# A change to a kernel

A Trainium2 kernel in raw Bass. Each change is traced through the code before it is run; then its result is given, and at the end why.

## The inputs

From the reference program:

~~~python
D_MODEL = 2048
BATCH = 1
SEQ = 256
DEPTH = 1
ATT_HEADS = 16
ATT_KV_HEADS = 2
HEAD_DIM = 64
ATT_WIDTH = ATT_HEADS * HEAD_DIM
KV_WIDTH = ATT_KV_HEADS * HEAD_DIM
GROUP = ATT_HEADS // ATT_KV_HEADS
WINDOW = 128
BLOCK = 128
ROT_DIM = HEAD_DIM // 4
ROPE_THETA = 500000.0
HG_HEADS = 8
HG_EXPAND = 128
HG_HEAD_V = 128
HG_F_WIDTH = HG_HEADS * HG_EXPAND
HG_V_WIDTH = HG_HEADS * HG_HEAD_V
CHUNK = 64
N_LB = DEPTH + 1
FFN_HIDDEN = ((8 * D_MODEL // 3 + 255) // 256) * 256
N_MOD = 6
IN_COLS = ATT_WIDTH + 2 * KV_WIDTH + 2 * HG_F_WIDTH + 2 * HG_V_WIDTH + 2 * D_MODEL
EPS = 1e-6
PLE_DIM = 256
ATT_HEAD_DIM = 64
ATT_WIDTH_2 = D_MODEL // 2
ATT_HEADS_2 = ATT_WIDTH_2 // ATT_HEAD_DIM
BAND_CHUNKS = 9
MAX_REL_DIST = 256
GLA_HEADS = 4
GLA_WIDTH = D_MODEL // 2
GLA_DV = GLA_WIDTH // GLA_HEADS
GLA_KEY_WIDTH = GLA_WIDTH // 2
GLA_DK = GLA_KEY_WIDTH // GLA_HEADS
GLA_GATE_RANK = 16
GLA_GATE_TAU = 16.0
MIX_WIDTH = ATT_WIDTH_2 + GLA_WIDTH
D_FF = 5632
CONV_WIDTH = 3
def setup_inputs(seed=0):
    out = dict(first_inputs(seed))
    for name, value in second_inputs(seed + 1).items():
        if name != "x":
            out[name + "_2"] = value
    return out
def setup_inputs(seed=0):
    import zlib
    import numpy as np
    out = dict(_drawn_inputs(seed))
    spreads = {}
    factors = {'attn_sinks': 2.68,
     'hg_lower_bounds': 3.502,
     'gla_norm_w_2': 3.563,
     'b_ffn_conv_2': 4.668,
     'norm_ple_w_2': 27.221,
     'att_rel_bias_2': 3.854}
    for name, (base, spread) in spreads.items():
        noise = np.random.default_rng([zlib.crc32(name.encode()), seed]).standard_normal(out[name].shape)
        drawn = base * np.exp(spread * noise) if base else spread * noise
        out[name] = __import__('jax').numpy.asarray(drawn.astype(out[name].dtype))
    for name, factor in factors.items():
        out[name] = (out[name] * factor).astype(out[name].dtype)
    return out
~~~

## The kernel

This version passes the check below. Parts that the changes do not touch are left out, as marked.

~~~python
from contextlib import ExitStack, contextmanager
import numpy as np
import concourse.bass as bass
from concourse import mybir
from concourse.alu_op_type import AluOpType as ALU
ACT = mybir.ActivationFunctionType
AX_X = mybir.AxisListType.X
F32 = mybir.dt.float32
F32R = mybir.dt.float32r
I32 = mybir.dt.int32
P = 128
TOK = 256
TT = TOK // P
D = 2048
KD = D // P
COLS = 512
KU = 4
EPS = 1e-6
ATT_H, KV_H, HD = 16, 2, 64
ATT_W, KV_W = ATT_H * HD, KV_H * HD
HG_H, HG_D = 8, 128
HG_W = HG_H * HG_D
CHUNK = 64
FFN = 5632
ROT_HALF = HD // 8
# ... lines 26 to 37 left out
RANK = 16
# ... lines 39 to 48 left out
LEVELS = [32, 16, 8, 4, 2, 1]
INV_FREQ = np.float32(ROPE_THETA) ** (-np.arange(0, 2 * ROT_HALF, 2, dtype=np.float32)
                                      / np.float32(2 * ROT_HALF))
ROUNDER = 12582912.0
TURN_PARTS = [6.28125, int((2 * np.pi - 6.28125) * 2 ** 21) / 2 ** 21]
# ... lines 54 to 60 stand in the diff
        self.mod_units = weight_units = 0
        self.split_at = []
        def mod_unit():
            self.items.append((2 * len(self.units), "mod", self.mod_units))
            self.units.append(("mod", self.mod_units, KU, COLS))
# ... lines 66 to 76 left out
        if quarters:
# ... lines 78 to 81 left out
            groups = []
# ... lines 83 to 100 left out
        self.sums = [next(g for g in range(len(groups)) if sum(mod[:g + 1]) >= 4 * (n + 1))
                     for n in range(self.mod_units // 4)]
# ... lines 103 to 111 left out
        for j in range(len(self.units)):
            self.occ.append(per[j % 4])
            per[j % 4] += 1
        self.per = per
        plan.fill = [a + iters * b for a, b in zip(plan.fill, per)]
# ... lines 117 to 126 stand in the diff
            i, idx = i + 1, idx - len(self.halves)
        g, j, h, _ = self.halves[idx]
        at = self.split_at[j] + h
        after = self.split_turn
        if idx + 1 < len(self.halves):
            after = self.split_at[self.halves[idx + 1][1]] + self.halves[idx + 1][2]
        full = 16 * (self.fill0[j % 4] + i * self.per[j % 4] + self.occ[j] + 1)
        return (self.split0 + i * self.split_turn + at, at % 4, after - at,
                2 * (self.n0 + i * self.turn + j) + h, j % 4, h, full, self.units[j][3])
    def vector_items(self, i, idx):
        if idx >= len(self.halves):
            i, idx = i + 1, idx - len(self.halves)
        at = next(n for n, x in enumerate(self.items) if x[1:] == ("half", idx))
# ... lines 140 to 154 left out
    def done(self, i, g):
        g_, j, h, _ = self.halves[self.end[g] - 1]
        return 4 + self.split0 + i * self.split_turn + self.split_at[j] + h + 1
# ... lines 158 to 160 left out
    def freed(self, i, g):
        return self.free(i, g) + 1
class Plan:
    def __init__(self):
        self.n, self.split, self.fill, self.q, self.mod_units = 0, 0, [0] * 4, [0, 0], 0
        full = (KD, COLS)
        half = (ATT_W // P, COLS)
        self.first = Phase(self, 1, [full, full, (KD, 2 * KV_W), full], quarters=True)
        self.mix_in = Phase(self, 1, [None] * 4 + [full] * 7
                            + [full, half] * (2 * D // COLS) + [full] * (D // COLS),
                            mod=[0] * 4 + [2, 2, 2, 1, 1, 2, 2] + [0] * 4 + [2, 1] * 3
                            + [3, 1] * 3 + [4, 4, 4, 3])
        self.up1, self.down1 = [], []
        for _, n in FFN_PARTS:
            self.up1.append(Phase(self, n, [full, full]))
# ... lines 176 to 182 stand in the diff
            self.down2.append(Phase(self, 2, [(4 * n, COLS), (4 * n, COLS)]))
        self.proj = Phase(self, 1, [(2 * PLE // P, COLS)] * 2)
        self.q = [n + 1 for n in self.q]
        self.ple = Phase(self, 1, [full] * (D // COLS))
ALL_BANKS = (1, 1, 1, 1)
SIDE = {
# ... lines 189 to 208 left out
    (12, 1): [("level2", ALL_BANKS)],
    (13, 1): [("level3", ALL_BANKS)],
    (13, 2): [("level4", ALL_BANKS)],
    (15, 0): [("level5", ALL_BANKS)],
    (16, 1): [("rec0_k", ALL_BANKS)],
# ... lines 214 to 221 stand in the diff
    (25, 2): [("mod_in7", (0, 0, 0, 1))],
    (26, 0): [("merged_a", ALL_BANKS)],
# ... lines 224 to 231 left out
LEVEL_FACTORS = {(10, 2): 0, (11, 1): 1, (12, 0): 2, (13, 0): 3, (13, 1): 4, (14, 1): 5}
LEVEL_GRAM = {(11, 0): 0, (11, 2): 1, (12, 1): 2, (13, 1): 3, (13, 2): 4, (15, 0): 5}
# ... lines 234 to 240 stand in the diff
    (4, 2): [("attn1_s0", ALL_BANKS)],
    (5, 1): [("attn1_t0", ALL_BANKS)],
    (5, 2): [("attn1_s1", ALL_BANKS)],
    (6, 0): [("attn1_v0", (1, 0, 0, 0))],
    (6, 1): [("attn1_t1", ALL_BANKS)],
# ... lines 246 to 250 left out
    (9, 1): [("attn1_t3", ALL_BANKS)],
    (9, 2): [("gate", (1, 1, 0, 0))],
    (10, 0): [("attn1_v3", (1, 0, 0, 0))],
    (10, 1): [("att1", ALL_BANKS)],
    (11, 2): [("gla", (1, 1, 0, 0)), ("rec1_k", (0, 0, 1, 1))],
# ... lines 256 to 262 stand in the diff
VALUES_2 = {(6, 0): 0, (7, 0): 1, (9, 0): 2, (10, 0): 3}
def parts(phase, g):
    n = phase.end[g] - (phase.end[g - 1] if g else 0)
# ... lines 266 to 269 left out
    for at in sorted(SIDE):
# ... lines 271 to 274 left out
    for at in sorted(SIDE_2):
# ... lines 276 to 281 left out
    at, full, base, full_base = [0] * 4, [0] * 4, {}, {}
    for name, uses in bank_uses(plan):
        base[name], full_base[name] = tuple(at), tuple(full)
        at = [a + u for a, u in zip(at, uses)]
# ... lines 286 to 295 left out
def build_program(nc, a, out):
    plan = Plan()
    bank0, bank_full0 = bank_bases(plan)
    with ExitStack() as ctx:
        def sb(name, shape, dt=F32):
            return ctx.enter_context(nc.sbuf_tensor(name, shape, dt))
        sems = {}
        def sem(name):
            if name not in sems:
                sems[name] = ctx.enter_context(nc.semaphore(name))
            return sems[name]
        X0 = -(-nc.sbuf_base // 32) * 32
        x = sb("x", [P, TT, D])
        tokbuf = sb("tokbuf", [P, TT, D])
        h_hi = sb("h_hi", [P, KD, TOK], F32R)
        h_lo = sb("h_lo", [P, KD, TOK], F32R)
        raw = sb("raw", [P, 4, KU, COLS])
        w_hi = sb("w_hi", [P, 4, 2, COLS], F32R)
        w_lo = sb("w_lo", [P, 4, 2, COLS], F32R)
        GATE0 = -(-nc.sbuf_base // 32) * 32
        gate_row = sb("gate_row", [P, D])
# ... lines 317 to 327 left out
        stats = sb("stats", [P, 8, 4])
        minus_half = sb("minus_half", [P, 16])
# ... lines 330 to 421 left out
        junk_p = place("junk_p", 0, [P, D])
        proj = place("proj", 8, [P, 4, TT, COLS])
        sig_p = place("sig_p", 24, [P, 2, TT, COLS])
        out_sq = place("out_sq", 32, [P, TT, D // COLS])
        part_sq = place("part_sq", 49, [P, 2, TT, D // COLS])
        part_sq4 = place("part_sq4", 59, [P, TT, D // COLS])
        out_row = place("out_row", 48, [P, D])
        psum = [ctx.enter_context(nc.psum_tensor(f"psum{n}", [P, 2, COLS], F32)) for n in range(2)]
        bank = ctx.enter_context(nc.psum_tensor("bank", [P, 4, COLS], F32))
# ... lines 431 to 434 left out
        split_hi, split_lo, w_used = sem("split_hi"), sem("split_lo"), sem("w_used")
        psum_free = [sem("psum_free0"), sem("psum_free1")]
# ... lines 437 to 445 left out
            def __init__(self, eng, name):
                self.eng, self.sem, self.n = eng, sem(name), 0
# ... lines 448 to 536 left out
        def mod_pe(pe, ph, i, g, only=None):
# ... lines 538 to 550 left out
        def mod_dve(dve, ph, i, g, only=None):
# ... lines 552 to 581 left out
        def split_w_lo(dve, ph, i, first, last):
            for idx in range(first, last):
                m, slot, _, _, rs, h, full, ncol = ph.half(i, idx)
                for kind, turn, n, number, inc in ph.vector_items(i, idx):
                    if kind == "mod":
                        add_mod(dve, ph, turn, n, number, inc)
                        continue
                    dve.wait_ge(split_hi, m + 1)
                    nc.vector.tensor_tensor(w_lo[:, slot, :, 0:ncol],
                                            raw[:, rs, 2 * h:2 * h + 2, 0:ncol],
                                            w_hi[:, slot, :, 0:ncol].bitcast(F32),
                                            ALU.subtract).then_inc(split_lo, inc)
        def span(ph, g, final=False, part=None):
            first = (ph.end[g - 1] if g else 0) + 4
            last = ph.end[g] + 4
            if part is not None:
                first, last = first + part[0], first + part[1]
            if final:
                first, last = min(first, len(ph.halves)), min(last, len(ph.halves))
            return first, last
        def products(pe, ph, i, g, hi, lo, k_first=0, transposed=False, ready=None,
                     hidden=None, part=None):
            ps = psum[ph.pair[g]]
            start, stop = (ph.end[g - 1] if g else 0), ph.end[g]
            part = part or (0, stop - start)
            if part[0] == 0:
                pe.wait_ge(psum_free[ph.pair[g]], ph.free(i, g))
            for idx in range(start + part[0], start + part[1]):
                _, slot, inc, m, _, _, _, ncol = ph.half(i, idx)
                pe.wait_ge(split_lo, 8 + m + 1)
                if hidden and hidden[2] == 0 and idx % 2 == 0:
                    pe.wait_ge(hidden[0], hidden[1] + ph.halves[idx][3] // 4)
                if ready:
                    tile_ready(pe, ready, (k_first + ph.halves[idx][3]) // 2)
                for kk in range(2):
                    k = k_first + ph.halves[idx][3] + kk
                    first = idx == start and kk == 0
                    last = idx == stop - 1 and kk == 1
                    wh, wl = w_hi[:, slot, kk, :], w_lo[:, slot, kk, :]
                    if not transposed:
                        for t in range(TT):
                            o = ps[:, t, 0:ncol]
                            xh, xl = hi[:, k, t * P:(t + 1) * P], lo[:, k, t * P:(t + 1) * P]
                            pe.matmul(o, xh, wh[:, 0:ncol], start=first, stop=False,
                                      skip_group_check=True)
                            pe.matmul(o, xh, wl[:, 0:ncol], start=False, stop=False,
                                      skip_group_check=True)
                            mm = pe.matmul(o, xl, wh[:, 0:ncol], start=False, stop=last,
                                           skip_group_check=True)
                    else:
                        for f in range(-(-ncol // P)):
                            n = min(P, ncol - f * P)
                            o = ps[0:n, f // 2, (f % 2) * TOK:(f % 2 + 1) * TOK]
                            fh, fl = wh[:, f * P:f * P + n], wl[:, f * P:f * P + n]
                            pe.matmul(o, fh, hi[:, k, :], start=first and f % 2 == 0, stop=False,
                                      skip_group_check=True)
                            pe.matmul(o, fh, lo[:, k, :], start=False, stop=False,
                                      skip_group_check=True)
                            mm = pe.matmul(o, fl, hi[:, k, :], start=False, stop=last,
                                           skip_group_check=True)
                mm.then_inc(w_used, inc)
# ... lines 643 to 734 left out
        def transpose_pe(pe, stage, src, tiles, r=None, first=0):
            for b in range(tiles // 2):
                transpose_pair_pe(pe, stage, src, b, r, first)
        def transpose_pair_pe(pe, stage, src, b, r=None, first=0):
# ... lines 739 to 749 left out
        def normed_products(pe, ph, stage, r, transposed=False):
# ... lines 751 to 778 left out
        def split_dve(dve, stage, hi, lo, tiles, gain=None, shift=None, between=None):
# ... lines 780 to 803 left out
            for b in range(tiles // 2):
# ... lines 805 to 814 left out
                for k in range(2):
                    f = 2 * b + k
                    ins = nc.vector.scalar_tensor_tensor(
                        lo[:, f, :], bank[:, b % 4, k * TOK:(k + 1) * TOK], gain[:, f:f + 1],
                        hi[:, f, :].bitcast(F32), ALU.mult, ALU.subtract)
                ins.then_inc(bank_free[b % 4], 1)
# ... lines 821 to 826 left out
        def squares_act(act, src):
            for t in range(TT):
                if t:
                    act.wait_ge(sem("squares"), t)
                nc.scalar.activation(junk0[:], src[:, t, :], ACT.Square,
                                     accum_out=stats[:, 0, t:t + 1]).then_inc(sem("squares"), 1)
        def rms_pool(pool, chain, r):
            pool.wait_ge(sem("squares"), 2 * (r + 1))
            chain(nc.gpsimd.tensor_scalar(stats[:, r, 2:4], stats[:, r, 0:2], 1.0 / D, EPS,
                                          ALU.mult, ALU.add))
            nc.gpsimd.tensor_tensor(stats[:, r, 2:4], stats[:, r, 2:4], minus_half[:, 0:2],
                                    ALU.pow).then_inc(sem("rms"), 1)
        def normed_dve(dve, r):
            dve.wait_ge(sem("rms"), r + 1)
            for t in range(TT):
                nc.vector.tensor_scalar(diag[:, t, :], ident[:], stats[:, r, 2 + t:3 + t], None,
                                        ALU.mult).then_inc(sem("normed"), 1)
        def part_squares_act(act, r, src, sums, c):
            for t in range(TT):
                nc.scalar.activation(junk[:, t * COLS:(t + 1) * COLS], src(t), ACT.Square,
                                     accum_out=sums[:, t, c]).then_inc(sem(f"part_squares{r}"), 1)
                act.wait_ge(sem(f"part_squares{r}"), TT * PART[r] + t + 1)
            PART[r] += 1
        PART = [0] * 8
        def part_sums_dve(dve, r, sums):
            dve.wait_ge(sem(f"part_squares{r}"), TT * D // COLS)
            nc.vector.tensor_reduce(stats[:, r, 0:2], sums, AX_X, ALU.add).then_inc(sem("squares"), 2)
        def residual_dve(dve, chain, r):
            dve.wait_ge(sem("rms"), r + 1)
# ... lines 856 to 862 left out
        def residual_squares_act(act, r):
            for c in range(D // COLS):
                for t in range(TT):
                    act.wait_ge(sem("x_ready"), 8 * (r // 2) + 2 * c + t + 1)
                    part = slice(c * COLS, (c + 1) * COLS)
                    nc.scalar.activation(junk[:, t * COLS:(t + 1) * COLS], x[:, t, part], ACT.Square,
                                         accum_out=part_sq[:, 1, t, c:c + 1]
                                         ).then_inc(sem(f"part_squares{r + 1}"), 1)
                    act.wait_ge(sem(f"part_squares{r + 1}"), TT * c + t + 1)
        def scores_pe(pe, r, b, q, k, k_tile):
            for hh in range(4):
# ... lines 874 to 876 left out
                kk = k[rows_, k_tile(h), :]
                pe.wait_ge(bank_free[hh], fill(f"attn{r}_s{b}", hh))
                pe.matmul(o[:, 0:P], q[rows_, h // 2, 0:P], kk[:, 0:P], start=True, stop=False,
                          skip_group_check=True)
                mm = pe.matmul(o[:, P:3 * P], q[rows_, h // 2, P:2 * P], kk, start=False, stop=True,
                               skip_group_check=True)
# ... lines 883 to 959 left out
        REC = [(HG_H, HG_D, qs, key, kend_t, scores, vh, state, fac[0]),
# ... lines 961 to 1093 left out
        at = 0
# ... lines 1095 to 1119 left out
        def _(sp):
# ... lines 1121 to 1155 left out
            for part, (g0, n) in enumerate(FFN_PARTS):
                load_phase(sp, plan.up1[part], lambda i, g, k0, nk, ncol: cut(
                    W_fi, k0, nk, (i + g0) * COLS + g * FFN, ncol))
                if part == 0:
                    sp.wait_ge(sem("x_ready"), 8)
# ... lines 1161 to 1178 left out
            ph = plan.proj
            for j in range(2):
                sp.wait_ge(split_lo, 2 * ph.unit_number(0, j) + 2)
                sp.dma_start(raw[:, j % 4].rearrange("p (k a) c -> p k (a c)", a=2),
# ... lines 1183 to 1191 stand in the diff
        @block.scalar
        def _(act):
            for i in range(N_FIRST, N_X):
# ... lines 1195 to 1206 left out
            for q in range(4):
                if q:
                    first_h_act(act, q)
                for g in range(4):
                    split_w_hi(act, ph, 0, *first_unit(q, g))
                    if q == 3 and g > 1:
                        act.wait_ge(w_used, ph.done(0, g - 2))
# ... lines 1214 to 1239 left out
            for g in range(4, len(ph.groups)):
                for s, part in enumerate(parts(ph, g)):
# ... lines 1242 to 1258 left out
                    if part[1] == ph.end[g] - (ph.end[g - 1] if g else 0):
                        act.wait_ge(w_used, ph.done(0, g))
# ... lines 1261 to 1272 left out
                        elif g < 11:
                            nc.scalar.activation(
                                tokbuf[:, :, D // 2 + (g - 9) * COLS:D // 2 + (g - 8) * COLS],
                                ps[:], ACT.Sigmoid).then_inc(free, 1)
                        elif g < 19 and g % 2:
                            if g > 11:
                                act.wait_ge(psum_free[ph.pair[g - 1]], ph.freed(0, g - 1))
                            nc.scalar.activation(sig_a[:], ps[:], ACT.Sigmoid).then_inc(free, 1)
                        elif g < 27 and g % 2:
                            if g > 19:
                                act.wait_ge(psum_free[ph.pair[g - 1]], ph.freed(0, g - 1))
                            nc.scalar.activation(sig_b[:], ps[:], ACT.Sigmoid).then_inc(free, 1)
                        elif g > 26:
                            part_squares_act(act, 1, lambda t: ps[:, t, :], part_sq[:, 0],
                                             slice(g - 27, g - 26))
                    if at == (5, 0):
                        for b in range(4):
                            act.wait_ge(bank_full[b], filled("rope", b))
                            nc.scalar.activation(q_t[:, 2 * b:2 * b + 2, :],
                                                 bank[:, b, :].rearrange("p (k t) -> p k t", k=2),
# ... lines 1293 to 1309 left out
                    if at == (19, 0):
                        act.wait_ge(w_used, ph.done(0, 18))
# ... lines 1312 to 1358 left out
            act.wait_ge(sem("rms"), 5)
            act.dma_start(w_up_g[:], a["w_gla_gate_up_2"][0]).then_inc(sem("w_up_g_full"), 16)
            ph = plan.mix_in2
            for g in range(len(ph.groups)):
                for s, part in enumerate(parts(ph, g)):
# ... lines 1364 to 1379 left out
                    if g <= 12 and s == 2:
# ... lines 1381 to 1383 left out
                        if g < 2:
                            nc.scalar.activation(q2_t[:, 4 * g:4 * g + 4, :], flat, ACT.Copy,
                                                 scale=HD ** -0.5).then_inc(free, 1)
# ... lines 1387 to 1415 left out
                        split_act(act, "att1", att1_hi, A2 // P)
                    if at == (11, 2):
# ... lines 1418 to 1430 stand in the diff
                                             ACT.Square, accum_out=part_sq[:, 0, t, bass.ds(i * 2 + g, 1)]
                                             ).then_inc(sem("part_squares5"), 1)
                    act.wait_ge(sem("part_squares5"), 2 * (2 * i + g + 1))
            split_act(act, "norm3", h_hi, KD, gain_of("norm_ffn_w_2"), between=plan.up2[0])
            act.dma_start(p_tok[:], a["p_2"].rearrange("l b (t p) c -> p (l b t) c", p=P)
                          ).then_inc(sem("p_full"), 16)
            for part, (g0, n) in enumerate(FFN_PARTS):
                ph = plan.up2[part]
                def up2_act(i, begun=0):
                    for g in range(2):
                        split_w_hi(act, ph, i, *span(ph, g, part=(begun, 8) if g == 0 else None))
                        act.wait_ge(w_used, ph.done(i, g))
# ... lines 1443 to 1450 left out
                        if g == 0:
                            act.wait_ge(psum_free[0], ph.freed(i, 0))
# ... lines 1453 to 1472 left out
            def proj_act(n):
                act.wait_ge(w_used, plan.proj.done(0, n // 2))
                nc.scalar.activation(proj[:, n], psum[n % 2][:], ACT.Copy).then_inc(psum_free[n % 2], 1)
            act.wait_ge(psum_free[1], plan.down2[1].freed(1, 1))
# ... lines 1477 to 1485 left out
            def out_squares_act(g):
                act.wait_ge(sem("ple_added"), g + 1)
                if g:
                    act.wait_ge(sem("out_squares"), TT * g)
                for t in range(TT):
# ... lines 1491 to 1510 stand in the diff
            dve.sem_inc(split_lo, 8)
            dve.sem_inc(psum_free[0], 1)
            dve.sem_inc(psum_free[1], 1)
            for b in range(4):
                dve.sem_inc(bank_free[b], 1)
            dve.sem_inc(sem("ada_used"), 4)
# ... lines 1517 to 1523 left out
            nc.vector.tensor_copy(bias_cols[:], bank[:, 0, 0:2 * KD]).then_inc(bank_free[0], 1)
# ... lines 1525 to 1538 left out
            for g in range(4):
                split_w_lo(dve, ph, 0, *first_unit(3, g))
                if g == 1:
# ... lines 1542 to 1553 left out
                    src = 0
# ... lines 1555 to 1594 left out
            for g in range(4, len(ph.groups)):
                for s, part in enumerate(parts(ph, g)):
# ... lines 1597 to 1667 left out
                    if at == (26, 0):
                        split_dve(dve, "merged_a", h_hi, h_lo, 8)
                    if at == (26, 1):
                        split_dve(dve, "merged_b", h_hi[:, 8:, :], h_lo[:, 8:, :], 4)
                    if at == (27, 0):
                        split_dve(dve, "merged_c", h_hi[:, 12:, :], h_lo[:, 12:, :], 4)
# ... lines 1674 to 1684 stand in the diff
            residual_dve(dve, chain, 1)
            normed_dve(dve, 2)
            split_dve(dve, "norm1", h_hi, h_lo, KD, a_cols[:, 1, :], mod_cols[:, 3 * KD:4 * KD], between=plan.up1[0])
            for part, (g0, n) in enumerate(FFN_PARTS):
                ph = plan.up1[part]
                def up1_dve(i, begun=0):
                    split_w_lo(dve, ph, i, *span(ph, 0, part=(begun, 8)))
                    split_w_lo(dve, ph, i, *span(ph, 1))
                    dve.wait_ge(psum_free[0], ph.freed(i, 0))
                    dve.wait_ge(w_used, ph.done(i, 1))
# ... lines 1695 to 1703 left out
                if part == 1:
                    for g in range(2):
                        dve.wait_ge(psum_free[g], plan.down1[0].freed(1, g))
                def down1_dve(i):
                    for g in range(2):
                        if g == 0:
                            dve.wait_ge(sem("hid_lo"), g0 + n + 1)
                        last = ph.end[g] - (ph.end[g - 1] if g else 0)
# ... lines 1712 to 1743 left out
            for g in range(len(ph.groups)):
                for s, part in enumerate(parts(ph, g)):
# ... lines 1746 to 1756 left out
                    if at == (9, 2):
                        for f in range(GLA_H):
# ... lines 1759 to 1761 left out
                            ins = nc.vector.tensor_scalar(k_end[:, f, :],
# ... lines 1763 to 1803 left out
                        recurrence_states_dve(dve, 1, (2,))
                    if at == (14, 0):
# ... lines 1806 to 1812 stand in the diff
            with turns(dve, ph.iters) as i:
                for g in range(2):
# ... lines 1815 to 1821 stand in the diff
            split_dve(dve, "norm3", h_hi, h_lo, KD, gain_of("norm_ffn_w_2"), between=plan.up2[0])
            for part, (g0, n) in enumerate(FFN_PARTS):
                ph = plan.up2[part]
                def up2_dve(i, begun=0):
                    for g in range(2):
# ... lines 1827 to 1829 left out
                        for tap, back in ((1, 1), (0, 2)):
                            for f in range(4):
                                c = bass.ds((i + g0) * 4 + g * (FFN // P) + f, 1)
                                u = psum[g][:, f // 2, (f % 2) * TOK:(f % 2 + 1) * TOK - back]
                                ins = nc.vector.scalar_tensor_tensor(
                                    dst[:, f, back:], u, conv_cols[:, tap, c], dst[:, f, back:],
                                    ALU.mult, ALU.add)
                            if tap == 1:
                                ins.then_inc(sem("conv_tap1"), 1)
                                dve.wait_ge(sem("conv_tap1"), 2 * (g0 + i) + g + 1)
                        ins.then_inc(psum_free[g], 1)
# ... lines 1841 to 1847 left out
                with turns(dve, ph.iters) as i:
                    for g in range(2):
                        split_w_lo(dve, ph, i, *span(ph, g))
                        dve.wait_ge(w_used, ph.done(i, g))
                        xs = x[:, :, bass.ds(i * 2 * COLS + g * COLS, COLS)]
                        nc.vector.tensor_tensor(xs, xs, psum[g][:], ALU.add).then_inc(psum_free[g], 1)
            part_sums_dve(dve, 6, part_sq4[:])
            split_w_lo(dve, plan.proj, 0, *span(plan.proj, 0))
            normed_dve(dve, 6)
            split_w_lo(dve, plan.proj, 0, *span(plan.proj, 1))
# ... lines 1858 to 1864 stand in the diff
                part = slice(g * COLS, (g + 1) * COLS)
                xs = x[:, :, part]
                nc.vector.tensor_tensor(xs, xs, sig_p[:, g % 2], ALU.add).then_inc(sem("ple_added"), 1)
                dve.wait_ge(sem("ple_added"), g + 1)
# ... lines 1869 to 1881 stand in the diff
            pool.sem_inc(sem("hid_lo"), 1)
            pool.sem_inc(sem("hid2_lo"), 1)
            pool.sem_inc(sem("hid_ready"), 1)
# ... lines 1885 to 1899 left out
            for f in range(ROT_HALF):
                ins = nc.gpsimd.memset(invf[:, f:f + 1], float(INV_FREQ[f]))
            ins.then_inc(sem("freqs"), 1)
# ... lines 1903 to 1981 left out
            for part, (g0, n) in enumerate(FFN_PARTS):
# ... lines 1983 to 1985 left out
                with turns(pool, n) as i:
                    pool.wait_ge(psum_free[1], ph.freed(i, 1))
# ... lines 1988 to 1994 left out
            for g in (9, 10):
                pool.wait_ge(psum_free[plan.mix_in2.pair[g]], plan.mix_in2.freed(0, g))
            recurrence_pool(pool, chain, 1, gla_gain)
            rms_pool(pool, chain, 5)
            for part, (g0, n) in enumerate(FFN_PARTS):
                ph = plan.up2[part]
                if part:
                    pool.wait_ge(w_used, plan.down2[0].done(1, 1))
                with turns(pool, n) as i:
                    pool.wait_ge(psum_free[1], ph.freed(i, 1))
                    pool.wait_ge(sem("gelu"), g0 + i + 1)
                    pool.wait_ge(sem("hid2_lo"), g0 + i + 1)
                    nc.gpsimd.tensor_tensor(hid[:], act_g[:], act_u[:], ALU.mult
                                            ).then_inc(sem("hid_ready"), 1)
# ... lines 2009 to 2015 stand in the diff
            pe.wait_ge(sem("ident_ready"), 1)
            pe.wait_ge(sem("params_first"), 16 * N_FIRST)
# ... lines 2018 to 2028 left out
            def gram(stage, stationary, moving, nbanks):
                for b in range(nbanks):
                    pe.wait_ge(bank_free[b], fill(stage, b))
                    for n in range(4):
                        z = 4 * b + n
                        part = slice((z % 2) * P, (z % 2 + 1) * P)
                        mm = pe.matmul(bank[:, b, n * P:(n + 1) * P], stationary[:, z // 2, part],
                                       moving[:, z // 2, part], start=(n == 0), stop=(n == 3),
                                       skip_group_check=True)
                    mm.then_inc(bank_full[b], 1)
# ... lines 2039 to 2141 left out
            for g in range(1, len(ph.groups)):
                for s, part in enumerate(parts(ph, g)):
# ... lines 2144 to 2160 left out
                    if at == (9, 0):
                        pe.wait_ge(psum_free[ph.pair[8]], ph.freed(0, 8))
                        pe.wait_ge(bank_free[1], fill("low_rank", 1))
                        for t in range(TT):
                            mm = pe.matmul(bank[0:RANK, 1, t * P:(t + 1) * P], lr_tok[:, t, :], ident[:],
                                           start=(t == 0), stop=(t == 1), skip_group_check=True)
                        mm.then_inc(bank_full[1], 1)
                    if at == (9, 2):
                        pe.wait_ge(bank_free[1], emptied("low_rank", 1))
                        pe.wait_ge(sem("w_up_g_full"), 16)
                        for f in range(GLA_H):
                            if f % 2 == 0:
                                pe.wait_ge(bank_free[f // 2], fill("gate", f // 2))
                            mm = pe.matmul(bank[:, f // 2, (f % 2) * TOK:(f % 2 + 1) * TOK],
                                           w_up_g[:, f * P:(f + 1) * P], gate_lr[:], start=(f % 2 == 0),
                                           stop=(f % 2 == 1), skip_group_check=True)
                            if f % 2:
                                mm.then_inc(bank_full[f // 2], 1)
# ... lines 2179 to 2185 left out
                    if at == (13, 0):
                        for n in (11, 12):
                            pe.wait_ge(psum_free[ph.pair[n]], ph.freed(0, n))
                        recurrence_updates_pe(pe, 1, (0, 1))
                    if at == (13, 1):
# ... lines 2191 to 2197 stand in the diff
            with turns(pe, ph.iters) as i:
                for g in range(2):
                    products(pe, ph, i, g, h_hi[:, A2 // P:, :], h_lo[:, A2 // P:, :],
                             ready="heads1" if g == 0 else None)
            pe.wait_ge(sem("normed"), 8)
            normed_products(pe, plan.up2[0], "norm3", 5, transposed=True)
            for part, (g0, n) in enumerate(FFN_PARTS):
# ... lines 2205 to 2214 left out
                with turns(pe, ph.iters) as i:
                    for g in range(2):
                        products(pe, ph, i, g, hid_hi, hid_lo, hidden=(sem("hid2_lo"), g0 + 2, g))
            tile_ready(pe, "ple", 0)
            ph = plan.proj
            for n in range(4):
                _, slot, inc, m, *_ = ph.half(0, n)
                k = n % 2
                pe.wait_ge(split_lo, 8 + m + 1)
                for c in range(2):
                    if k == 0:
                        pe.wait_ge(psum_free[c], ph.free(0, c) + n // 2)
                    wh, wl = w_hi[:, slot, c, :], w_lo[:, slot, c, :]
                    for t in range(TT):
                        o = psum[c][:, t, :]
                        xh, xl = p_hi[:, k, t * P:(t + 1) * P], p_lo[:, k, t * P:(t + 1) * P]
                        pe.matmul(o, xh, wh, start=k == 0, stop=False, skip_group_check=True)
                        pe.matmul(o, xh, wl, start=False, stop=False, skip_group_check=True)
                        mm = pe.matmul(o, xl, wh, start=False, stop=k == 1, skip_group_check=True)
# ... lines 2234 to 2241 stand in the diff
        "att_rel_bias_2", "w_gla_gate_up_2", "b_gla_gate_2", "gla_norm_w_2", "w_out_2",
        "norm_ffn_w_2", "w_ffn_up_2", "w_ffn_conv_2", "b_ffn_conv_2", "w_ffn_down_2",
        "norm_ple_w_2", "w_ple_gate_2", "w_ple_proj_2", "final_norm_w_2"]
# ... lines 2245 to 2260 left out
~~~

## The check

Each version is built for the chip and then run in the instruction-level simulator with its race detector on. The run must end, and the outputs must be finite and agree with the reference within bounds. A version can fail by a data race, a semaphore race, a deadlock, NaN or inf, wrong values, a read of memory that it has not written, or a refusal by the build. The simulator fills memory that was never written with NaN and refuses most reads of bytes that still belong to an earlier tile.

## Change 1, to the kernel above

~~~diff
--- before.py
+++ after.py
@@ -54,7 +54,7 @@
 TURN_PARTS.append(float(np.float32(2 * np.pi - sum(TURN_PARTS))))
 FFN_PARTS = [(0, 6), (6, 5)]
 class Phase:
-    def __init__(self, plan, iters, groups, mod=None, quarters=False):
+    def __init__(self, plan, iters, groups, mod=None, quarters=False, pair0=0):
         self.iters, self.groups = iters, groups
         self.halves, self.units, self.end, self.items = [], [], [], []
         mod = mod or [0] * len(groups)
@@ -117,10 +117,11 @@
         self.q0, self.qper = list(plan.q), [0, 0]
         self.pair, self.use = [], []
         for g, group in enumerate(self.groups):
-            self.pair.append(g % 2)
-            self.use.append(self.qper[g % 2])
+            p = (g + pair0) % 2
+            self.pair.append(p)
+            self.use.append(self.qper[p])
             if group is not None and not (quarters and g > 1):
-                self.qper[g % 2] += 1
+                self.qper[p] += 1
         plan.q = [a + iters * b for a, b in zip(plan.q, self.qper)]
     def half(self, i, idx):
         if idx >= len(self.halves):
@@ -176,7 +177,7 @@
             self.down1.append(Phase(self, 2, [(4 * n, COLS), (4 * n, COLS)], mod=[0, 4]))
         self.mix_in2 = Phase(self, 1, [full] * 8 + [(KD, RANK)] + [full] * 4
                              + [half] * (D // COLS))
-        self.mix_out2 = Phase(self, D // COLS // 2, [half, half])
+        self.mix_out2 = Phase(self, D // COLS // 2, [half, half], pair0=1)
         self.up2, self.down2 = [], []
         for _, n in FFN_PARTS:
             self.up2.append(Phase(self, n, [full, full]))
@@ -214,8 +215,8 @@
     (17, 0): [("rec0_u0", (1, 1, 0, 0)), ("rec0_u1", (0, 0, 1, 1))],
     (17, 1): [("rec0_u2", (1, 1, 0, 0))],
     (17, 2): [("rec0_o", ALL_BANKS)],
-    (18, 1): [("mod_in3", (0, 0, 0, 1))],
     (19, 0): [("heads0", ALL_BANKS)],
+    (19, 1): [("mod_in3", (0, 0, 0, 1))],
     (19, 2): [("mod_in4", (0, 0, 0, 1))],
     (21, 2): [("mod_in5", (0, 0, 0, 1))],
     (23, 2): [("mod_in6", (0, 0, 0, 1))],
@@ -234,7 +235,7 @@
 SCORES = {(5, 2): 0, (6, 2): 1, (7, 2): 2, (8, 2): 3}
 TURN = {(6, 1): 0, (7, 1): 1, (8, 1): 2, (9, 1): 3}
 VALUES = {(7, 0): 0, (8, 0): 1, (9, 0): 2, (10, 0): 3}
-MOD_SUM = {(6, 0): 0, (9, 0): 1, (11, 1): 2, (18, 1): 3, (19, 2): 4, (21, 2): 5, (23, 2): 6, (25, 2): 7,
+MOD_SUM = {(6, 0): 0, (9, 0): 1, (11, 1): 2, (19, 1): 3, (19, 2): 4, (21, 2): 5, (23, 2): 6, (25, 2): 7,
            (27, 2): 8, (28, 1): 9, (29, 1): 10, (30, 1): 11}
 MERGED = [("merged_a", b) for b in range(4)] + [("merged_b", b) for b in range(2)] + [("merged_c", b) for b in range(2)]
 SIDE_2 = {
@@ -256,7 +257,7 @@
     (13, 0): [("rec1_u0", (1, 1, 0, 0)), ("rec1_u1", (0, 0, 1, 1))],
     (13, 1): [("rec1_u2", (1, 1, 0, 0))],
     (14, 0): [("rec1_o", ALL_BANKS)],
-    (15, 0): [("heads1", ALL_BANKS)],
+    (15, 1): [("heads1", ALL_BANKS)],
 }
 SCORES_2 = {(4, 2): 0, (5, 2): 1, (6, 2): 2, (7, 2): 3}
 TURN_2 = {(5, 1): 0, (6, 1): 1, (7, 1): 2, (9, 1): 3}
@@ -1183,9 +1184,9 @@
                              cut(W_pp, 0, 2, 2 * j * COLS, 2 * COLS)).then_inc(raw_full[j % 4], 16)
             load_phase(sp, plan.ple, lambda i, g, k0, nk, ncol: cut(W_pg, k0, nk, g * COLS, ncol))
             o = out.rearrange("b (t p) d -> p (b t) d", p=P)
-            for n in range(2):
-                for t in range(TT):
-                    sp.wait_ge(sem(f"result{t}"), n + 1)
+            for t in range(TT):
+                for n in range(2):
+                    sp.wait_ge(sem(("result0", "result1", "result2")[t + t * n]), 1 if t else n + 1)
                     half = slice(n * D // 2, (n + 1) * D // 2)
                     sp.dma_start(o[:, t, half], tokbuf[:, t, half]).then_inc(sem("stored"), 16)
             sp.wait_ge(sem("stored"), 16 * 2 * TT)
@@ -1418,13 +1419,13 @@
                         recurrence_keys_act(act, 1)
                     if at == (14, 0):
                         recurrence_squares_act(act, 1)
-                    if at == (15, 0):
+                    if at == (15, 1):
                         split_act(act, "heads1", h_hi[:, A2 // P:, :], GLA_W // P)
             ph = plan.mix_out2
             with turns(act, ph.iters) as i:
                 for g in range(2):
                     split_w_hi(act, ph, i, *span(ph, g))
-                    act.wait_ge(psum_free[g], ph.freed(i, g))
+                    act.wait_ge(psum_free[ph.pair[g]], ph.freed(i, g))
                     for t in range(TT):
                         nc.scalar.activation(junk[:, t * COLS:(t + 1) * COLS],
                                              x[:, t, bass.ds(i * 2 * COLS + g * COLS, COLS)],
@@ -1491,20 +1492,35 @@
                     nc.scalar.activation(junk_p[:, t * COLS:(t + 1) * COLS], x[:, t, g * COLS:(g + 1) * COLS],
                                          ACT.Square, accum_out=out_sq[:, t, g:g + 1]
                                          ).then_inc(sem("out_squares"), 1)
+            last = len(ph.groups) - 1
             for g in range(len(ph.groups)):
                 split_w_hi(act, ph, 0, *span(ph, g, True, part=(0 if g else 4, 8)))
+                if g == last:
+                    break
                 act.wait_ge(w_used, ph.done(0, g))
                 if g > 1:
                     act.wait_ge(sem("ple_added"), g - 1)
                 nc.scalar.activation(sig_p[:, g % 2], psum[g % 2][:], ACT.Sigmoid).then_inc(psum_free[g % 2], 1)
                 if g:
                     out_squares_act(g - 1)
-            out_squares_act(3)
-            act.wait_ge(sem("rms"), 8)
-            act.wait_ge(sem("out_gained"), 4)
-            for n in range(2):
-                half = tokbuf[:, 0, n * D // 2:(n + 1) * D // 2]
-                nc.scalar.activation(half, half, ACT.Identity, scale=stats[:, 7, 2:3]).then_inc(sem("result0"), 1)
+            out_squares_act(last - 1)
+            part = slice(last * COLS, D)
+            for t in range(TT):
+                if t == 0:
+                    act.wait_ge(sem("ple_tile"), 1)
+                    act.wait_ge(sem("ple_added"), last - 1)
+                else:
+                    act.wait_ge(w_used, ph.done(0, last))
+                nc.scalar.activation(sig_p[:, last % 2, t], psum[last % 2][:, t, :], ACT.Sigmoid
+                                     ).then_inc(sem("sig_tile"), 1)
+                act.wait_ge(sem("ple_added"), last + t + 1)
+                act.wait_ge(sem("out_squares"), TT * last + t)
+                nc.scalar.activation(junk_p[:, t * COLS:(t + 1) * COLS], x[:, t, part], ACT.Square,
+                                     accum_out=out_sq[:, t, last:last + 1]).then_inc(sem("out_squares"), 1)
+            act.wait_ge(sem("rms"), 9)
+            act.wait_ge(sem("out_gained"), last + 2)
+            half = tokbuf[:, 1, 0:D // 2]
+            nc.scalar.activation(half, half, ACT.Identity, scale=stats[:, 7, 3:4]).then_inc(sem("result1"), 1)
         @block.vector
         def _(dve):
             chain = Chain(dve, "dve_order")
@@ -1674,11 +1690,19 @@
                     if g > 26 and at == (g, 2):
                         c = g - 27
                         part_ = slice(c * COLS, (c + 1) * COLS)
-                        dve.wait_ge(sem("part_squares1"), 2 * (c + 1))
+                        pair = ph.pair[g]
+                        if c < 3:
+                            dve.wait_ge(sem("part_squares1"), 2 * (c + 1))
+                        else:
+                            dve.wait_ge(w_used, ph.done(0, g))
                         dve.wait_ge(bank_free[3], emptied(f"mod_in{8 + c}", 3))
-                        nc.vector.tensor_tensor(tokbuf[:, :, part_], psum[ph.pair[g]][:],
-                                                gate_row[:, part_].unsqueeze(1).to_broadcast([P, TT, COLS]),
-                                                ALU.mult).then_inc(psum_free[ph.pair[g]], 1)
+                        ins = nc.vector.tensor_tensor(tokbuf[:, :, part_], psum[pair][:],
+                                                      gate_row[:, part_].unsqueeze(1).to_broadcast([P, TT, COLS]),
+                                                      ALU.mult)
+                        ins.then_inc(psum_free[pair] if c < 3 else sem("y_gated0"), 1)
+            dve.wait_ge(sem("part_squares1"), TT * D // COLS)
+            dve.wait_ge(sem("y_gated0"), 1)
+            dve.sem_inc(psum_free[pair], 1)
             part_sums_dve(dve, 1, part_sq[:, 0])
             split_w_lo(dve, plan.up1[0], 0, 3, 4)
             dve.wait_ge(sem("x_again"), 16)
@@ -1806,7 +1830,7 @@
                         recurrence_sums_dve(dve, 1)
                     if at == (14, 1):
                         recurrence_outputs_dve(dve, 1)
-                    if at == (15, 0):
+                    if at == (15, 1):
                         split_dve(dve, "heads1", h_hi[:, A2 // P:, :], h_lo[:, A2 // P:, :],
                                   GLA_W // P)
             ph = plan.mix_out2
@@ -1815,7 +1839,8 @@
                     split_w_lo(dve, ph, i, *span(ph, g, part=(0, 3)))
                     dve.wait_ge(w_used, ph.done(i, g))
                     xs = x[:, :, bass.ds(i * 2 * COLS + g * COLS, COLS)]
-                    nc.vector.tensor_tensor(xs, xs, psum[g][:], ALU.add).then_inc(psum_free[g], 1)
+                    pair = ph.pair[g]
+                    nc.vector.tensor_tensor(xs, xs, psum[pair][:], ALU.add).then_inc(psum_free[pair], 1)
                     split_w_lo(dve, ph, i, *span(ph, g, part=(3, 4)))
             part_sums_dve(dve, 5, part_sq[:, 0])
             normed_dve(dve, 5)
@@ -1858,7 +1883,8 @@
             split_dve(dve, "norm4", h_hi, h_lo, KD, gain_of("norm_ple_w_2"), between=plan.ple)
             ph = plan.ple
             dve.wait_ge(sem("out_row_full"), 16)
-            for g in range(len(ph.groups)):
+            last = len(ph.groups) - 1
+            for g in range(last):
                 split_w_lo(dve, ph, 0, *span(ph, g, True, part=(0 if g else 4, 8)))
                 dve.wait_ge(psum_free[g % 2], ph.freed(0, g))
                 chain(nc.vector.tensor_tensor(sig_p[:, g % 2], sig_p[:, g % 2], proj[:, g], ALU.mult))
@@ -1869,13 +1895,26 @@
                 nc.vector.tensor_tensor(tokbuf[:, :, part], xs,
                                         out_row[:, part].unsqueeze(1).to_broadcast([P, TT, COLS]), ALU.mult
                                         ).then_inc(sem("out_gained"), 1)
-            dve.wait_ge(sem("out_squares"), 2 * (D // COLS))
-            nc.vector.tensor_reduce(stats[:, 7, 0:2], out_sq[:], AX_X, ALU.add).then_inc(sem("squares"), 2)
-            dve.wait_ge(sem("out_gained"), 4)
-            dve.wait_ge(sem("rms"), 8)
-            for n in range(2):
-                half = tokbuf[:, 1, n * D // 2:(n + 1) * D // 2]
-                nc.vector.tensor_scalar(half, half, stats[:, 7, 3:4], None, ALU.mult).then_inc(sem("result1"), 1)
+            split_w_lo(dve, ph, 0, *span(ph, last, True))
+            part = slice(last * COLS, D)
+            for t in range(TT):
+                gated = sig_p[:, last % 2, t]
+                dve.wait_ge(sem("sig_tile"), t + 1)
+                chain(nc.vector.tensor_tensor(gated, gated, proj[:, last, t], ALU.mult))
+                xs = x[:, t, part]
+                nc.vector.tensor_tensor(xs, xs, gated, ALU.add).then_inc(sem("ple_added"), 1)
+                dve.wait_ge(sem("ple_added"), last + t + 1)
+                nc.vector.tensor_tensor(tokbuf[:, t, part], xs, out_row[:, part], ALU.mult
+                                        ).then_inc(sem("out_gained"), 1)
+                dve.wait_ge(sem("out_squares"), TT * last + t + 1)
+                nc.vector.tensor_reduce(stats[:, 7, t:t + 1], out_sq[:, t, :], AX_X, ALU.add
+                                        ).then_inc(sem("squares"), 1)
+                dve.wait_ge(sem("out_gained"), last + t + 1)
+                dve.wait_ge(sem("rms"), 8 + t)
+                for n in range(t, 2):
+                    half = tokbuf[:, t, n * D // 2:(n + 1) * D // 2]
+                    nc.vector.tensor_scalar(half, half, stats[:, 7, 2 + t:3 + t], None, ALU.mult
+                                            ).then_inc(sem(("result0", "result2")[t]), 1)
         @block.gpsimd
         def _(pool):
             chain = Chain(pool, "pool_order")
@@ -2009,7 +2048,11 @@
                     pool.wait_ge(sem("hid_ready"), 2 + g0 + i)
                     split_hidden(pool, i, g0, "hid2")
             rms_pool(pool, chain, 6)
-            rms_pool(pool, chain, 7)
+            for t in range(TT):
+                pool.wait_ge(sem("squares"), 14 + t + 1)
+                one = stats[:, 7, 2 + t:3 + t]
+                chain(nc.gpsimd.tensor_scalar(one, stats[:, 7, t:t + 1], 1.0 / D, EPS, ALU.mult, ALU.add))
+                nc.gpsimd.tensor_tensor(one, one, minus_half[:, 0:1], ALU.pow).then_inc(sem("rms"), 1)
         @block.tensor
         def _(pe):
             pe.sem_inc(w_used, 4)
@@ -2191,7 +2234,7 @@
                         recurrence_updates_pe(pe, 1, (2,))
                     if at == (14, 0):
                         recurrence_outputs_pe(pe, 1)
-                    if at == (15, 0):
+                    if at == (15, 1):
                         pe.wait_ge(sem("heads1_ready"), 1)
                         transpose_pe(pe, "heads1", tokbuf, GLA_W // P, first=A2 // P)
             ph = plan.mix_out2
@@ -2234,8 +2277,29 @@
                 mm.then_inc(w_used, inc)
             pe.wait_ge(sem("normed"), 10)
             normed_products(pe, plan.ple, "norm4", 6)
-            for g in range(1, len(plan.ple.groups)):
-                products(pe, plan.ple, 0, g, h_hi, h_lo)
+            ph, last = plan.ple, len(plan.ple.groups) - 1
+            for g in range(1, last):
+                products(pe, ph, 0, g, h_hi, h_lo)
+            products(pe, ph, 0, last, h_hi, h_lo, part=(0, 4))
+            for t in range(TT):
+                o = psum[ph.pair[last]][:, t, :]
+                used = 0
+                for idx in range(ph.end[last] - 4, ph.end[last]):
+                    _, slot, inc, m, *_ = ph.half(0, idx)
+                    used += inc
+                    if t == 0:
+                        pe.wait_ge(split_lo, 8 + m + 1)
+                    for kk in range(2):
+                        k = ph.halves[idx][3] + kk
+                        wh, wl = w_hi[:, slot, kk, :], w_lo[:, slot, kk, :]
+                        xh, xl = h_hi[:, k, t * P:(t + 1) * P], h_lo[:, k, t * P:(t + 1) * P]
+                        pe.matmul(o, xh, wh, start=False, stop=False, skip_group_check=True)
+                        pe.matmul(o, xh, wl, start=False, stop=False, skip_group_check=True)
+                        mm = pe.matmul(o, xl, wh, start=False, stop=k == KD - 1, skip_group_check=True)
+                if t == 0:
+                    mm.then_inc(sem("ple_tile"), 1)
+                else:
+                    mm.then_inc(w_used, used)
 _INS = ["x", "c", "positions", "w_ada", "b_ada", "g_pre_mix", "g_post_mix", "g_pre_ffn",
         "g_post_ffn", "w_in", "attn_sinks", "w_attn_proj", "hg_lower_bounds", "hg_norm",
         "w_hgrn_proj", "w_out", "w_ffn_in", "w_ffn_out", "p_2", "norm_mix_w_2", "w_in_2",
~~~

### Trace

1. The hunks in order.
- `Phase` gains `pair0`; `mix_out2` uses `pair0=1`, so its two groups swap PSUM pairs.
- `mod_in3` moves from (18, 1) to (19, 1) in `SIDE` and `MOD_SUM`.
- `heads1` moves from (15, 0) to (15, 1) in `SIDE_2`, scalar, vector and tensor code.
- SP stores tile 0 then tile 1, waiting on `result0`, `result1`, `result2`.
- Scalar `mix_out2` waits on `psum_free[ph.pair[g]]`.
- The scalar tail of `ple` handles group 3 one tile at a time, with `ple_tile` and `sig_tile`.
- Vector reads group 30 of `mix_in` after `w_used` rather than after the squares; `y_gated0` is new.
- Vector `mix_out2` uses `psum[pair]`.
- The vector tail, the pool's last rms and the PE's last `ple` group are done per tile.

2. Pairs. `mix_in2` has 8+1+4+4 = 17 groups, so its last, group 16, uses pair 0. With `pair0=1`, `mix_out2` uses pair 1 for g=0 and pair 0 for g=1, on both trips; `up2[0]` starts on pair 0. `self.use` and `self.qper` are both kept by `p`, so each pair gains one use per trip as before. `products` reads `psum[ph.pair[g]]`, and the scalar wait and vector read and increment follow the same index. The body of `free` is left out, so its indexing cannot be confirmed; the printed users agree.

3. Does `mod_in3` at (19, 1) come too late or block? The cumulative `mod` counts are 12 through g=14, then 14, 15, 17, 18, 20 for g=15..19 and 21 at g=20. Sum 3 needs 16 units, complete by g=17, and sum 4 needs 20, complete by g=19. Both sums still run in order, and `bank_uses` sorts `SIDE`, so `heads0` then `mod_in3` get consistent fill counts. An accumulator reused two sums later would first be wanted by unit 20, in group 20. Even if vector stopped there, PE at (19, 1) needs only group 19 halves, which were split four halves ahead. No printed line closes a cycle. The accumulator code is left out.

4. `heads1` at (15, 1). Group 15 is a half group, like 13 and 14, whose part 1 already exists in `SIDE_2` or in `recurrence_outputs_dve`. Groups 13 to 16 are the attention half, and the `h_hi[:, A2 // P:, :]` reader is `mix_out2`, with `ready="heads1"`. All three engines moved together, and nothing else is listed at (15, 1).

5. PE tail of `ple`. Groups are 8 halves, ends 8, 16, 24, 32. `products(... part=(0, 4))` handles 24..27, waits for pair 1 and issues the start. The new loop handles 28..31 for t=0, then t=1, all with start=False, so each sum continues in its own bank: `psum[1]` is [P, 2, 512] fp32 and one t is 2 KiB. Halves 28..31 need all four slots, whose previous holders 24..27 are released by the first part. Scalar splits `span(ph, 3, True, (0, 8))` = 28..32 and vector the same. `w_used` is raised once with `used`, the sum of four increments, on the last t=1 matmul, after every read of the slots, and reaches `done(0, 3)`. The Trainium skill states that matmuls complete in program order, so `ple_tile` on the final t=0 matmul covers that bank.

6. Scalar and vector tail. Does scalar reading `psum[1][:, 0]` collide with PE writing `psum[1][:, 1]`? They are separate banks, so no. Scalar waits `ple_added` >= 2, the vector add of group 1, before overwriting `sig_p[:, 1]`. Vector raises `ple_added` to 3 in its loop, then 4 and 5; scalar waits 4 and 5. `out_squares` stands at 6 after `out_squares_act(2)`, then 7 and 8; vector waits 7 and 8. `proj[:, 3]` was already covered when vector waited for pair 1 in group 1, after `proj_act(3)` raised the same semaphore. No engine awaits a later act of its own.

7. Norm counts. `squares` is 14 after r=6, then 15 and 16, matching the pool's `14 + t + 1`. `rms` is 7, then 8 and 9; vector waits 8 and 9, scalar 9. `out_gained` is 3, 4, 5; vector waits 4 and 5, scalar 5. `stats[:, 7, t:t+1]` and `2 + t` are disjoint per t, and the pool's in-place power is behind `chain`.

8. Stores. `[t + t * n]` gives 0, 0, 1, 2. `result0` receives two vector increments and is awaited at 1 and 2; `result1` gets one from scalar; `result2` gets one from vector, because `range(1, 2)` has one trip. Scalar scales `tokbuf[:, 1, 0:1024]` and vector columns 1024..2047, so they do not overlap. `stored` reaches 64.

9. Group 30. Vector now waits `w_used` at `done(0, 30)` and reads `psum[0]` while `part_squares_act` may read the same two banks. Can a value change? Both only read PSUM; vector writes `tokbuf`, scalar writes `junk` and `part_sq`. The pair is released by `dve.sem_inc(psum_free[pair], 1)` only after `part_squares1` >= 8 and `y_gated0` >= 1, so PE cannot overwrite under either reader, and the total stays one. `bank_free[3]` still orders `gate_row`. The Trainium skill's PSUM page warns that two engines reading one bank and quadrant together raise a collision on the chip. A checker applying that to reads would refuse this step. As a memory-order question, two reads need no order.

10. Weighing. Every printed count and slot agrees. The riskiest new access is the unordered pair of reads in group 30: it changes no bytes, and the delayed `sem_inc` closes the later overwrite. A bank-conflict report there is the main remaining possibility, with the unseen `free` behind it. The forecast is a pass with moderate confidence.

Verdict before the run: it passes the check (chance of passing: 60 in 100).

### Result

The version failed with a data race.

~~~text
PsumBankConflict: PSUM bank conflict (core 0): DVE READ(psum0) and the earlier Activation READ(psum0) both use PSUM bank 0, partitions 0-31, and nothing orders them: the earlier instruction is Activation instruction #363 and engine DVE is only synchronized with Activation instructions through #362.
Prior Instruction I-2937 : ACT Activation wait:S[w_used]>=220 out=[dt.float32@junk_90_set:[[2048, 128], [1, 512]], dt.float32@part_sq_126_set+3:[[16, 128], [1, 1]]] in=[dt.float32@psum0_set:[[1024, 128], [1, 512]], 0, 1, 0] func=ActivationFunctionType.Square  update:S[part_squares1]++1
Current Instruction I-6875 : DVE TensorTensor wait:S[bank_free3]>=39 out=[dt.float32@tokbuf_set+1536:[[4096, 128], [2048, 2], [1, 512]]] in=[dt.float32@psum0_set:[[1024, 128], [1, 1024]], dt.float32@gate_row_set+1536:[[2048, 128], [0, 2], [1, 512]]] op=AluOpType.mult  update:S[y_gated0]++1
~~~

## Trying a fix

Step 9 named this fault: DVE #I-6875 reads both `psum0` banks after only `w_used`, unordered against Activation #363, the tile-0 square reading bank 0. Waiting per tile on `part_squares1` (7, then 8) orders each bank yet lets vector read bank 0 beside scalar's bank 1.

~~~diff
--- before.py
+++ after.py
@@ -1692,12 +1692,9 @@
                         part_ = slice(c * COLS, (c + 1) * COLS)
                         pair = ph.pair[g]
-                        if c < 3:
-                            dve.wait_ge(sem("part_squares1"), 2 * (c + 1))
-                        else:
-                            dve.wait_ge(w_used, ph.done(0, g))
                         dve.wait_ge(bank_free[3], emptied(f"mod_in{8 + c}", 3))
-                        ins = nc.vector.tensor_tensor(tokbuf[:, :, part_], psum[pair][:],
-                                                      gate_row[:, part_].unsqueeze(1).to_broadcast([P, TT, COLS]),
-                                                      ALU.mult)
+                        for t in range(TT):
+                            dve.wait_ge(sem("part_squares1"), TT * c + t + 1)
+                            ins = nc.vector.tensor_tensor(tokbuf[:, t, part_], psum[pair][:, t, :],
+                                                          gate_row[:, part_], ALU.mult)
                         ins.then_inc(psum_free[pair] if c < 3 else sem("y_gated0"), 1)
             dve.wait_ge(sem("part_squares1"), TT * D // COLS)
~~~

Scalar raises `part_squares1` to 2c+1 after bank 0 and waits for it before squaring tile 1, so each vector read now follows scalar's read of the same bank. The last increment still comes after both tiles, so release counts stay unchanged. The new risk is small: one more vector instruction per group. The unrun tail of `ple`, with its new semaphores and per-tile sums, is the larger risk that the first fault may have hidden. Chance of passing: 80 in 100.

The patched version passed the check.

The pass confirms that waits for 7 and 8 on `part_squares1` order each bank; the patched version was not run on a chip. The patch cures the fault but gives up vector's start on `w_used` alone in group 30. It also splits the reads of groups 27 to 29, which were already ordered. Bank 1 could be ordered the other way if vector read tile 1 first and scalar waited for that read between the two Squares, with vector still waiting for 7 before tile 0. "after only `w_used`" is inexact: vector also waited on `bank_free[3]`, which by the message did not order its read after Activation #363.

## Why change 1 failed

The deciding rule is on the Trainium skill's PSUM page, and the check enforces it: ScalarE and VectorE reads of one bank and quadrant collide, and when they overlap on trn2 the run ends with error 1004 and mostly wrong data. A chip is exposed too. Before the change, `dve.wait_ge(sem("part_squares1"), 2 * (c + 1))` put vector's read behind both Squares.

The trace in hindsight. Step 9 went wrong. It found the exact pair, and both instructions do only read PSUM, but it then closed the case with "As a memory-order question, two reads need no order." It assumed that unordered reads are harmless. The PSUM page it cited goes further: ScalarE-read with VectorE-read on one bank and quadrant raised the error on every execute measured, and colliding readers mostly got wrong data. The result counts this conflict as a data race.

Step 10 repeats the error: "it changes no bytes" is false on a chip, and the delayed `sem_inc` closes only the overwrite. The patched version passed with the other hunks unchanged, so the run showed no second fault; none of those hunks was tested alone.

To carry over. When a change removes the wait between accesses by two different engines to PSUM, check that something still orders them in every bank and quadrant they share, even if both only read, since on trn2 two such accesses collide when they overlap in time.
